# Placement of the second-half embedding load and transpose steps in the gated output phase

A Trainium2 kernel in Tile, reviewed for correctness before it was run.

## The reference

~~~python
import math
import jax, jax.numpy as jnp
from jax import lax
import numpy as np
D_MODEL = 2048
BATCH = 1
SEQ = 1024
DEPTH = 1
D_MIX = D_MODEL
POOL_WIDTH = D_MIX // 2
SSM_WIDTH = D_MIX - POOL_WIDTH
POOL_WINDOWS = (2, 4, 8, 16)
N_POOL_GROUPS = len(POOL_WINDOWS)
POOL_GROUP = POOL_WIDTH // N_POOL_GROUPS
SSM_GROUP = 16
N_SSM_GROUPS = SSM_WIDTH // SSM_GROUP
SSM_STATE = 64
PLE_DIM = 256
EPS = 1e-6
DT_MIN = 1e-3
DT_MAX = 1e-1
A_RE_MAX = -1e-4
kernel_name = "hybrid_pool_s5_parallel_heads"
def rmsnorm(x, gain):
    x32 = x.astype(jnp.float32)
    y = x32 * lax.rsqrt(jnp.mean(x32 * x32, axis=-1, keepdims=True) + EPS)
    return (y * gain.astype(jnp.float32)).astype(x.dtype)
def pool_mixer(u, w_pool, pool_scale):
    B, L, _ = u.shape
    ug = u.astype(jnp.float32).reshape(B, L, N_POOL_GROUPS, POOL_GROUP)
    t = jnp.arange(L)
    outs = []
    for g, w in enumerate(POOL_WINDOWS):
        v = ug[:, :, g]
        cs = jnp.cumsum(v, axis=1)
        lagged = jnp.pad(cs, ((0, 0), (w, 0), (0, 0)))[:, :L]
        count = jnp.minimum(t + 1, w).astype(jnp.float32)[None, :, None]
        outs.append((cs - lagged) / count - v)
    pooled = jnp.stack(outs, axis=2)
    mixed = jnp.einsum('blgc,gcd->blgd', pooled, w_pool.astype(jnp.float32))
    out = mixed.reshape(B, L, POOL_WIDTH) * pool_scale.astype(jnp.float32)
    return out.astype(u.dtype)
def _scan_combine(e1, e2):
    ar1, ai1, br1, bi1 = e1
    ar2, ai2, br2, bi2 = e2
    ar = ar2 * ar1 - ai2 * ai1
    ai = ar2 * ai1 + ai2 * ar1
    br = ar2 * br1 - ai2 * bi1 + br2
    bi = ar2 * bi1 + ai2 * br1 + bi2
    return (ar, ai, br, bi)
def ssm_mixer(u, a_re, a_im, log_dt, b_re, b_im, c_re, c_im, d_skip, w_glu):
    B, L, _ = u.shape
    f32 = jnp.float32
    u32 = u.astype(f32).reshape(B, L, N_SSM_GROUPS, SSM_GROUP)
    lam_re = jnp.minimum(a_re.astype(f32), A_RE_MAX)
    lam_im = a_im.astype(f32)
    dt = jnp.exp(log_dt.astype(f32))[:, None]
    mag = jnp.exp(lam_re * dt)
    ang = lam_im * dt
    ab_re = mag * jnp.cos(ang)
    ab_im = mag * jnp.sin(ang)
    den = lam_re * lam_re + lam_im * lam_im
    n_re = ab_re - 1.0
    n_im = ab_im
    q_re = (n_re * lam_re + n_im * lam_im) / den
    q_im = (n_im * lam_re - n_re * lam_im) / den
    br = b_re.astype(f32)
    bi = b_im.astype(f32)
    bb_re = q_re[..., None] * br - q_im[..., None] * bi
    bb_im = q_re[..., None] * bi + q_im[..., None] * br
    bu_re = jnp.einsum('blgc,gnc->blgn', u32, bb_re)
    bu_im = jnp.einsum('blgc,gnc->blgn', u32, bb_im)
    shp = (1, L, N_SSM_GROUPS, SSM_STATE)
    a_re_t = jnp.broadcast_to(ab_re[None, None], shp)
    a_im_t = jnp.broadcast_to(ab_im[None, None], shp)
    _, _, s_re, s_im = lax.associative_scan(
        _scan_combine, (a_re_t, a_im_t, bu_re, bu_im), axis=1)
    y = (jnp.einsum('blgn,gcn->blgc', s_re, c_re.astype(f32))
         - jnp.einsum('blgn,gcn->blgc', s_im, c_im.astype(f32))
         + d_skip.astype(f32).reshape(N_SSM_GROUPS, SSM_GROUP) * u32)
    y = y.reshape(B, L, SSM_WIDTH)
    g = jax.nn.gelu(y)
    hg = g @ w_glu.astype(f32)
    out = hg[..., :SSM_WIDTH] * jax.nn.sigmoid(hg[..., SSM_WIDTH:])
    return out.astype(u.dtype)
def setup_inputs(seed: int = 0) -> dict:
    key = jax.random.key(seed)
    ks = jax.random.split(key, 20)
    f32 = jnp.float32
    n = lambda k, shape, s: jax.random.normal(k, shape, f32) * s
    x = jax.random.normal(ks[0], (BATCH, SEQ, D_MODEL), f32)
    p = jax.random.normal(ks[1], (DEPTH, BATCH, SEQ, PLE_DIM), f32)
    norm_gain = 1.0 + n(ks[2], (DEPTH, D_MODEL), 0.02)
    w_in = n(ks[3], (DEPTH, D_MODEL, 2 * D_MIX), D_MODEL ** -0.5)
    w_pool = n(ks[4], (DEPTH, N_POOL_GROUPS, POOL_GROUP, POOL_GROUP), POOL_GROUP ** -0.5)
    pool_scale = 1.0 + n(ks[5], (DEPTH, POOL_WIDTH), 0.02)
    a_re = -0.5 + n(ks[6], (DEPTH, N_SSM_GROUPS, SSM_STATE), 0.01)
    a_im = (math.pi * jnp.arange(SSM_STATE, dtype=f32))[None, None, :] + n(
        ks[7], (DEPTH, N_SSM_GROUPS, SSM_STATE), 0.01)
    log_dt = jax.random.uniform(ks[8], (DEPTH, N_SSM_GROUPS), f32,
                                math.log(DT_MIN), math.log(DT_MAX))
    b_scale = (2.0 * SSM_GROUP) ** -0.5
    b_re = n(ks[9], (DEPTH, N_SSM_GROUPS, SSM_STATE, SSM_GROUP), b_scale)
    b_im = n(ks[10], (DEPTH, N_SSM_GROUPS, SSM_STATE, SSM_GROUP), b_scale)
    c_scale = SSM_STATE ** -0.5
    c_re = n(ks[11], (DEPTH, N_SSM_GROUPS, SSM_GROUP, SSM_STATE), c_scale)
    c_im = n(ks[12], (DEPTH, N_SSM_GROUPS, SSM_GROUP, SSM_STATE), c_scale)
    d_skip = n(ks[13], (DEPTH, SSM_WIDTH), 1.0)
    w_glu = n(ks[14], (DEPTH, SSM_WIDTH, 2 * SSM_WIDTH), SSM_WIDTH ** -0.5)
    w_out = n(ks[15], (DEPTH, D_MIX, D_MODEL), D_MIX ** -0.5)
    w_ple = n(ks[16], (DEPTH, PLE_DIM, D_MODEL), PLE_DIM ** -0.5)
    w_ple_gate = n(ks[17], (DEPTH, D_MODEL, D_MODEL), D_MODEL ** -0.5)
    final_gain = 1.0 + n(ks[18], (D_MODEL,), 0.02)
    return {"x": x, "p": p, "norm_gain": norm_gain, "w_in": w_in, "w_pool": w_pool,
            "pool_scale": pool_scale, "a_re": a_re, "a_im": a_im, "log_dt": log_dt,
            "b_re": b_re, "b_im": b_im, "c_re": c_re, "c_im": c_im, "d_skip": d_skip,
            "w_glu": w_glu, "w_out": w_out, "w_ple": w_ple, "w_ple_gate": w_ple_gate,
            "final_gain": final_gain}
def reference(x, p, norm_gain, w_in, w_pool, pool_scale, a_re, a_im, log_dt, b_re, b_im,
              c_re, c_im, d_skip, w_glu, w_out, w_ple, w_ple_gate, final_gain):
    h = x
    for i in range(DEPTH):
        hn = rmsnorm(h, norm_gain[i])
        proj = hn @ w_in[i]
        pool_in = proj[..., :POOL_WIDTH]
        pool_gate = proj[..., POOL_WIDTH:2 * POOL_WIDTH]
        ssm_in = proj[..., 2 * POOL_WIDTH:2 * POOL_WIDTH + SSM_WIDTH]
        ssm_gate = proj[..., 2 * POOL_WIDTH + SSM_WIDTH:]
        ya = pool_mixer(pool_in, w_pool[i], pool_scale[i]) * jax.nn.silu(pool_gate)
        yb = ssm_mixer(ssm_in, a_re[i], a_im[i], log_dt[i], b_re[i], b_im[i],
                       c_re[i], c_im[i], d_skip[i], w_glu[i]) * jax.nn.silu(ssm_gate)
        h = h + jnp.concatenate([ya, yb], axis=-1) @ w_out[i]
        h = h + (p[i] @ w_ple[i]) * jax.nn.sigmoid(h @ w_ple_gate[i])
    return rmsnorm(h, final_gain)
_drawn_inputs = setup_inputs
def setup_inputs(seed=0):
    import zlib
    import numpy as np
    out = dict(_drawn_inputs(seed))
    spreads = {}
    factors = {'norm_gain': 5.666,
     'pool_scale': 22.026,
     'a_re': 64.0,
     'a_im': 41.92,
     'log_dt': 42.184,
     'b_re': 58.896,
     'b_im': 58.88,
     'c_re': 59.28,
     'c_im': 58.264,
     'final_gain': 8.054,
     'p': 7.946,
     'w_ple': 7.938,
     'w_ple_gate': 8.0}
    for name, (base, spread) in spreads.items():
        noise = np.random.default_rng([zlib.crc32(name.encode()), seed]).standard_normal(out[name].shape)
        drawn = base * np.exp(spread * noise) if base else spread * noise
        out[name] = __import__('jax').numpy.asarray(drawn.astype(out[name].dtype))
    for name, factor in factors.items():
        out[name] = (out[name] * factor).astype(out[name].dtype)
    return out
~~~

## The kernel before

This version deadlocked:

~~~text
DeadlockException: Deadlock detected!
Tile aux_12937 (needed by I-12938, InstMatmult from kernel.py::924) is waiting for a slot of tag 'aux' (without tag= or offset=, a tile's tag is its name) of pool 'aux_p' (bufs=4); all of that tag's slots are held by aux_12897, aux_12901, aux_12905, aux_12909.
Tile raw_12975 (needed by I-12976, InstDMACopy from kernel.py::153) is waiting for a slot of tag 'raw' (without tag= or offset=, a tile's tag is its name) of pool 'r_p' (bufs=3); all of that tag's slots are held by raw_12913, raw_12931, raw_12957.
If the tiles on a line above must be live at the same time, raise bufs= for their tag or give some of them another tag.
  line 1119, in kernel: with _tile.TileContext(nc) as tc:
~~~

Parts that the change does not touch are left out, as marked.

~~~python
from contextlib import ExitStack
import concourse.bass as bass
import concourse.tile as tile
from concourse import mybir
from concourse._compat import with_exitstack
from concourse.masks import make_identity
F32 = mybir.dt.float32
F32R = mybir.dt.float32r
I32 = mybir.dt.int32
AF = mybir.ActivationFunctionType
ALU = mybir.AluOpType
PSUM = bass.MemoryType.PSUM
DRAM = bass.MemoryType.DRAM
P = 128
L = 1024
HT = 512
D = 2048
KD = D // P
W = 1024
KW = W // P
G = 64
N = 64
C = 16
T = 8
NC = L // T
EPS = 1e-6
A_RE_MAX = -1e-4
MAGIC = 12582912.0
NW = 6
@with_exitstack
def hybrid_trunk(ctx: ExitStack, tc: tile.TileContext, x, p, norm_gain, w_in, w_pool, pool_scale,
# ... lines 32 to 48 left out
    cst = ctx.enter_context(tc.tile_pool(name="cst", bufs=1))
    s_p = ctx.enter_context(tc.tile_pool(name="s_p", bufs=32))
    q_p = ctx.enter_context(tc.tile_pool(name="q_p", bufs=2))
    r_p = ctx.enter_context(tc.tile_pool(name="r_p", bufs=3))
    w_p = ctx.enter_context(tc.tile_pool(name="w_p", bufs=NW))
    st_p = ctx.enter_context(tc.tile_pool(name="st_p", bufs=11))
    mm_p = ctx.enter_context(tc.tile_pool(name="mm_p", bufs=4, space=PSUM))
    aux_p = ctx.enter_context(tc.tile_pool(name="aux_p", bufs=4, space=PSUM))
    dr = ctx.enter_context(tc.tile_pool(name="dr", bufs=1, space=DRAM))
    ctx.enter_context(tc.manual_schedule())
    xT_d = dr.tile([D, L], F32, name="xT_d")
    u_d = dr.tile([W, T, NC], F32, name="u_d")
    g_d = dr.tile([W, T, NC], F32, name="g_d")
    sg_d = dr.tile([W, L], F32, name="sg_d")
    pg_d = dr.tile([W, L], F32, name="pg_d")
    ya_d = dr.tile([W, L], F32, name="ya_d")
    h_d = dr.tile([D, L], F32, name="h_d")
    B_d = dr.tile([P, G, P], F32, name="B_d")
    L_d = dr.tile([P, G, P], F32, name="L_d")
    K_d = dr.tile([G * C * P + P], F32, name="K_d")
    def st(dt=F32, shape=(P, HT), name="st"):
        return st_p.tile(list(shape), dt, tag="st", name=name)
    def slot(name):
        return s_p.tile([P, 2, HT], F32R, tag="S", name=name)
    def aux(name="aux"):
        return aux_p.tile([P, HT], F32, tag="aux", name=name)
# ... lines 75 to 89 left out
    ident = cst.tile([P, P], F32, name="ident")
    make_identity(nc, ident)
    ones = cst.tile([P, P], F32, name="ones")
    dve.memset(ones, 1.0)
    inv = cst.tile([P, 16], F32, name="inv")
    for i in range(16):
        pool.memset(inv[:, i:i + 1], 1.0 / (i + 1))
    sgn = cst.tile([P, 2], F32, name="sgn")
# ... lines 98 to 101 left out
    mhalf = cst.tile([P, 4], F32, name="mhalf")
    pool.memset(mhalf, -0.5)
    AR = cst.tile([P, 64], F32, name="AR")
    AI = cst.tile([P, 64], F32, name="AI")
    AR2 = cst.tile([P, 64], F32, name="AR2")
    AI2 = cst.tile([P, 64], F32, name="AI2")
    tA = cst.tile([P, 64], F32, name="tA")
    tB = cst.tile([P, 64], F32, name="tB")
    dT = cst.tile([16, G], F32, name="dT")
    parT = cst.tile([P, 40], F32, name="parT")
    mask = cst.tile([P, T], F32, name="mask")
# ... lines 113 to 116 left out
    rstd = cst.tile([P, L], F32, tag="rs", name="rstd")
    ssq = cst.tile([P, 2, 4, 8], F32, name="ssq")
    rs4 = cst.tile([P, 2, 4], F32, name="rs4")
# ... lines 120 to 146 left out
    def load(c):
        ch = chunks[c]
        ch["raw"] = r_p.tile([P, 4, P], F32, tag="raw", name="raw")
# ... lines 150 to 153 left out
    def split(s):
# ... lines 155 to 162 left out
        w = w_p.tile([P, 2, 2, P], F32R, tag="w", name="w")
# ... lines 164 to 166 left out
    def split_wide(raw):
        hi, lo = (w_p.tile([P, 2, 2, P], F32R, tag="w", name="w").rearrange(
# ... lines 169 to 172 left out
    def run_mats(s):
# ... lines 174 to 185 left out
        for key, ks, start, stop in sd["mats"]:
            if start:
                banks[key] = mm_p.tile([P, HT], F32, tag="mm", name="mm")
# ... lines 189 to 194 left out
    SA = 4
# ... lines 196 to 235 left out
    def x_load(h, j):
        if h and j < 6:
            xq[h, j] = s_p.tile([P, 4, 256], F32, tag="S", name="xs")
        else:
            if j % 4 == 0 or (h and j == 6):
                xq["t"] = q_p.tile([P, 4, 4, 256], F32, tag="Q", name="xq")
# ... lines 242 to 301 left out
    ALLK = list(range(KD))
    def in_cols(col):
        return w_in[:, :, col * P:(col + 1) * P]
    NH = 3
# ... lines 306 to 338 left out
    def ss_prep():
        qa = q_p.tile([P, 4096], F32, tag="Q", name="qa")
        qb = q_p.tile([P, 4096], F32, tag="Q", name="qb")
        PR = qa[:, 0:576].rearrange("p (i g) -> p i g", i=9)
        PI = qa[:, 576:1152].rearrange("p (i g) -> p i g", i=9)
# ... lines 344 to 560 left out
    V = {}
# ... lines 562 to 564 left out
    def ss_v():
        for i in range(2):
            V[i] = q_p.tile([P, 64, 64], F32, tag="Q", name="V")
# ... lines 568 to 719 left out
    def pool_start(gi):
        pw_t["f", gi] = q_p.tile([P, 4, L], F32, tag="Q", name="pf")
# ... lines 722 to 729 left out
    def pool_win(gi, m):
# ... lines 731 to 749 left out
        if m == 0:
            pw_t["r", gi] = q_p.tile([P, 2, 2, L], F32R, tag="Q", name="pd")
# ... lines 752 to 832 left out
    GK = list(range(KW))
# ... lines 834 to 860 left out
    def ya_split(ct, h):
        t = yat.pop((ct, h))
        if h == 0:
            if ct % 4 == 0:
                yat["q", ct // 4] = q_p.tile([P, 4, 2, HT], F32R, tag="Q", name="yaq")
# ... lines 866 to 879 left out
        def post(h):
            b = banks.pop((("h", mb), h))
            t = xtl.pop((mb, h))
            tt(dve, t, b, t, ALU.add)
            store(h_d[mb * P:(mb + 1) * P, h * HT:(h + 1) * HT], t)
        return post
    YK = [("ya", k) for k in range(KW)] + [("yb", k) for k in range(KW)]
    def o_block(mb, halves):
        block(w_out[:, :, mb * P:(mb + 1) * P], YK, halves, lambda k: k, ("h", mb), h_post(mb))
        for h in halves:
            steps[-3]["pre"].append(lambda h=h: xt_load(mb, h))
    i_c = len(steps)
    for h in range(2):
        for mb in range(3):
            o_block(mb, (h,))
    for ct in range(KW):
        steps[i_c + 2 * ct]["pre"].append(lambda ct=ct: ya_load(ct, 1))
        steps[i_c + 2 * ct + 2]["pre"].append(lambda ct=ct: ya_split(ct, 1))
    for mb in range(3, KD - 3):
        o_block(mb, (0, 1))
    i_c2 = len(steps)
    for h in range(2):
        for mb in range(KD - 3, KD):
            o_block(mb, (h,))
    i_d = len(steps)
    hl = {}
    def h_load(k, h):
        hl[k, h] = st(name="hl")
        sp.dma_start(out=hl[k, h], in_=h_d[k * P:(k + 1) * P, h * HT:(h + 1) * HT])
    def h_split(k, h):
        t = hl.pop((k, h))
        sl = slot("h")
        acts[("h", k), h] = sl
        act.copy(out=sl[:, 0], in_=t)
        tt(dve, sl[:, 1], t, f(sl[:, 0]), ALU.subtract)
    def p_load(k, h):
        hl["p", k, h] = st(name="pl")
        sp.dma_start(out=hl["p", k, h].rearrange("q (t c) -> q t c", t=4),
                     in_=p[h * HT:(h + 1) * HT, k * P:(k + 1) * P].rearrange(
                         "(t q) c -> q t c", q=P))
    def p_proc(k, h):
        t = hl.pop(("p", k, h))
        b = aux()
        for i in range(4):
            pe.transpose(b[:, i * P:(i + 1) * P], t[:, i * P:(i + 1) * P], ident)
        sl = slot("p")
        acts[("p", k), h] = sl
        act.copy(out=sl[:, 0], in_=b)
        tt(dve, sl[:, 1], b, f(sl[:, 0]), ALU.subtract)
    fin = {}
    o4 = cst.tile([P, 2, 4], F32, name="o4")
    CG = 4
    GW = D // CG
    def fg_load():
        t = cst.tile([P, L], F32, tag="rs", name="fg")
        sp.dma_start(out=t, in_=final_gain[0:L].partition_broadcast(P))
        fin["fg"] = [t[:, 0:GW], t[:, GW:]] + [st(name="fg") for _ in range(2)]
        for i in range(2):
            sp.dma_start(out=fin["fg"][2 + i],
                         in_=final_gain[L + i * GW:L + (i + 1) * GW].partition_broadcast(P))
    def nat(h, tb):
        return fin["nat", h][tb // 2][:, tb % 2]
    def hs_pre(k, h):
        hs = st(name="hs")
        a = acts[("h", k), h]
        tt(pool, hs, f(a[:, 0]), f(a[:, 1]), ALU.add)
        fin["hs", k, h] = hs
    def back(k, h):
        if k == 0:
            fin["nat", h] = [q_p.tile([P, 2, D], F32, tag="Q", name="nat") for _ in range(2)]
        hs = fin.pop(("hs", k, h))
        if k % 4 == 0:
            fin["b"] = [aux("bk") for _ in range(4)]
        for tb in range(4):
            pe.transpose(fin["b"][tb][:, (k % 4) * P:(k % 4 + 1) * P],
                         hs[:, tb * P:(tb + 1) * P], ident)
    def back_copy(cg, h):
        for tb in range(4):
            o = nat(h, tb)[:, cg * GW:(cg + 1) * GW]
            if tb % 2:
                dve.tensor_copy(out=o, in_=fin["b"][tb])
            else:
                act.copy(out=o, in_=fin["b"][tb])
        del fin["b"]
    def join(cg, h, tb):
        s = st(name="sig")
        act.activation(out=s, in_=banks.pop(("dg", cg, h, tb)), func=AF.Sigmoid)
        tt(dve, s, banks.pop(("dp", cg, h, tb)), s, ALU.mult)
        o = nat(h, tb)[:, cg * GW:(cg + 1) * GW]
        tt(dve, o, s, o, ALU.add)
        act.activation(out=s, in_=o, func=AF.Square, accum_out=ssq[:, h, tb, cg:cg + 1])
        if not (h and cg == CG - 1):
            tt(pool, o, o, fin["fg"][cg], ALU.mult)
    def norm(h, tb):
        r = o4[:, h, tb:tb + 1]
        dve.tensor_reduce(out=r, in_=ssq[:, h, tb, 0:CG], axis=mybir.AxisListType.X, op=ALU.add)
        ts(dve, r, r, 1.0 / D, ALU.mult, EPS, ALU.add)
        tt(pool, r, r, mhalf[:, 0:1], ALU.pow)
        return r
    def final(h):
        for tb in range(4):
            r = norm(h, tb)
            yield
            for j in range(2):
                o = nat(h, tb)[:, j * 1024:(j + 1) * 1024]
                if j:
                    act.activation(out=o, in_=o, func=AF.Identity, scale=r)
                else:
                    ts(dve, o, o, r, ALU.mult)
            store(out[h * HT + tb * P:h * HT + (tb + 1) * P], nat(h, tb))
            yield
    def last(tb):
        h, n = 1, nat(1, tb)
        r = norm(h, tb)
        o = n[:, 3 * GW:]
        stt(o, o, r, fin["fg"][3], ALU.mult, ALU.mult)
        act.activation(out=n[:, 0:1024], in_=n[:, 0:1024], func=AF.Identity, scale=r)
        o = n[:, 2 * GW:3 * GW]
        ts(dve, o, o, r, ALU.mult)
        for j in range(2):
            sp.dma_start(out=out[HT + tb * P:HT + (tb + 1) * P, j * 1024:(j + 1) * 1024],
                         in_=n[:, j * 1024:(j + 1) * 1024])
    def wide(cg, h):
        return w_ple_gate[:, :, cg * GW:(cg + 1) * GW]
    def tok(tb):
        return slice(tb * P, (tb + 1) * P)
    def mm():
        return mm_p.tile([P, HT], F32, tag="mm", name="mm")
    def embed(cg, h):
        for k in range(2):
            wide_step(chunk(w_ple[:, k, cg * GW:(cg + 1) * GW], 4),
                      [(("dp", cg, h, tb), aux, (("p", k), h), tok(tb), None, k == 0, k == 1)
                       for tb in range(4)])
    for h in range(2):
        for cg in range(CG):
            s0 = len(steps)
            if h and cg == CG - 1:
                break
            for k in range(KD):
                wide_step(chunk(w_ple_gate[:, k, cg * GW:(cg + 1) * GW], 4),
                          [(("dg", cg, h, tb), mm, (("h", k), h), tok(tb), None, k == 0,
                            k == KD - 1) for tb in range(4)],
                          post=[lambda tb=tb, cg=cg, h=h: join(cg, h, tb) for tb in range(4)]
                          if k == KD - 1 else ())
                if k == 11:
                    embed(cg, h)
            at = s0 + (5 if h and cg == 0 else 1)
            for i in range(4):
                k = 4 * cg + i
                steps[at + i]["pre"].append(lambda k=k, h=h: hs_pre(k, h))
                steps[at + i + 1]["pre"].append(lambda k=k, h=h: back(k, h))
            steps[at + 5]["pre"].append(lambda cg=cg, h=h: back_copy(cg, h))
    i_e = len(steps)
    cg = CG - 1
    for tb in range(4):
        for c0 in range(0, KD, 4):
            wide_step(None, [(("dg", cg, 1, tb), mm, (("h", c0 + i), 1), tok(tb), ("wl", c0 + i),
                              c0 + i == 0, c0 + i == KD - 1) for i in range(4)],
                      post=[lambda tb=tb: join(cg, 1, tb), lambda tb=tb: last(tb)]
                      if tb and c0 == 12 else ())
        if tb == 0:
            embed(cg, 1)
            steps[-1]["post"].extend([lambda: join(cg, 1, 0), lambda: last(0)])
    for i in range(4):
        k = 4 * cg + i
        steps[i_e - 2 + i]["pre"].append(lambda k=k: hs_pre(k, 1))
        steps[i_e + i // 2]["pre"].append(lambda k=k: back(k, 1))
    steps[i_e + 2]["pre"].append(lambda: back_copy(cg, 1))
    wl = {}
    def wl_load(k):
        wl[k] = st(name="wlr")
        sp.dma_start(out=wl[k], in_=w_ple_gate[:, k, cg * GW:])
    def wl_split(k):
        raw = wl.pop(k)
        if k < 14:
            sl = slot("wl")
            hi, lo = sl[:, 0], sl[:, 1]
        elif k == 14:
            hi, lo = st(F32R, name="wlh"), st(F32R, name="wll")
        else:
            acts["wl", k] = split_wide(raw)
            return
        acts["wl", k] = hi, lo
        act.copy(out=hi, in_=raw)
        tt(dve, lo, raw, f(hi), ALU.subtract)
    i_d1 = i_d + 18 * CG
    for k in range(KD):
        at = i_d1 + 2 + 3 * k if k < 14 else i_d1 + 48 + 2 * (k - 14)
        steps[at]["pre"].append(lambda k=k: wl_load(k))
        steps[min(at + 3, i_e) if k < 15 else i_e]["pre"].append(lambda k=k: wl_split(k))
    steps[i_d + 6]["pre"].append(fg_load)
    steps[i_d1 + 1]["pre"].append(lambda: bg.append(final(0)))
    for k in range(2):
        steps[i_c2 + 4 * k]["pre"].append(lambda k=k: p_load(k, 0))
        steps[i_c2 + 4 * k + 3]["pre"].append(lambda k=k: p_proc(k, 0))
    for k in range(KD):
        at = i_c2 + 8 + k if k < 6 else i_c2 + 24 + 1 + k
        steps[at]["pre"].append(lambda k=k: h_load(k, 0))
        steps[at + 3]["pre"].append(lambda k=k: h_split(k, 0))
    for k in range(2):
        steps[i_d1 - 9 + 2 * k]["pre"].append(lambda k=k: p_load(k, 1))
        steps[i_d1 - 6 + 2 * k]["pre"].append(lambda k=k: p_proc(k, 1))
    for k in range(KD):
        at = i_d + 10 + 3 * k if k < 14 else i_d1 - 13 + (k - 14) * 2
        steps[at]["pre"].append(lambda k=k: h_load(k, 1))
        steps[at + 2]["pre"].append(lambda k=k: h_split(k, 1))
    for j in range(2):
        x_load(0, j)
    b0 = aux()
    pe.transpose(b0[:, 0:40], par, ident[0:40, 0:40])
    pe.transpose(b0[:, 40:48], mk, ident[0:T, 0:T])
    dve.tensor_copy(out=parT, in_=b0[:, 0:40])
    dve.tensor_copy(out=mask, in_=b0[:, 40:48])
    emit_loads()
    for j in range(2, 8):
        x_load(0, j)
    for s in range(len(steps)):
        emit(s)
    assert not bg, "state-space work left over"
    emit_stores(True)
_INS = ["x", "p", "norm_gain", "w_in", "w_pool", "pool_scale", "a_re", "a_im", "log_dt", "b_re",
        "b_im", "c_re", "c_im", "d_skip", "w_glu", "w_out", "w_ple", "w_ple_gate", "final_gain"]
_OUTS = [((1, 1024, 2048), "float32")]
def kernel(**inputs):
    import numpy as _np
    import concourse.bacc as _bacc
    import concourse.tile as _tile
    from concourse import mybir as _mybir
    from concourse.bass_utils import run_bass_kernel_spmd as _run
    nc = _bacc.Bacc("TRN2", target_bir_lowering=False, num_devices=1)
    arrays, args = {}, []
    for name in _INS:
        a = _np.ascontiguousarray(inputs[name])
        arrays[f"in_{name}_dram"] = a
        args.append(nc.dram_tensor(f"in_{name}_dram", a.shape, _mybir.dt.from_np(a.dtype),
                                   kind="ExternalInput").ap())
    for i, (shape, dtype) in enumerate(_OUTS):
        dt = _mybir.dt.from_np(_np.dtype(dtype))
        args.append(nc.dram_tensor(f"out_{i}_dram", shape, dt, kind="ExternalOutput").ap())
    with _tile.TileContext(nc) as tc:
        hybrid_trunk(tc, *args)
    r = _run(nc, [arrays], core_ids=[0])
    got = tuple(r.results[0][f"out_{i}_dram"] for i in range(len(_OUTS)))
    return got[0]
~~~

## The change

The last phase multiplies the hidden state by `w_ple_gate` and the embedding `p` by `w_ple`, one half of the tokens at a time. Embedding tiles for the second half are loaded, transposed through an `aux` PSUM bank and split into high and low parts while the first half is still running. The change issues these loads and transposes five steps earlier. The transposes then fall between the back-transposes of the last column group, which use all four `aux` banks, and that group's embedding product, which uses all four again.

~~~diff
--- before.py
+++ after.py
@@ -1076,10 +1076,10 @@
         at = i_c2 + 8 + k if k < 6 else i_c2 + 24 + 1 + k
         steps[at]["pre"].append(lambda k=k: h_load(k, 0))
         steps[at + 3]["pre"].append(lambda k=k: h_split(k, 0))
     for k in range(2):
-        steps[i_d1 - 9 + 2 * k]["pre"].append(lambda k=k: p_load(k, 1))
-        steps[i_d1 - 6 + 2 * k]["pre"].append(lambda k=k: p_proc(k, 1))
+        steps[i_d1 - 14 + 2 * k]["pre"].append(lambda k=k: p_load(k, 1))
+        steps[i_d1 - 11 + 2 * k]["pre"].append(lambda k=k: p_proc(k, 1))
     for k in range(KD):
         at = i_d + 10 + 3 * k if k < 14 else i_d1 - 13 + (k - 14) * 2
         steps[at]["pre"].append(lambda k=k: h_load(k, 1))
         steps[at + 2]["pre"].append(lambda k=k: h_split(k, 1))
~~~

## The check

The check is the build for the chip, then a run in the instruction-level simulator with its race detector on. The run must end, and the outputs must be finite and agree with the reference within bounds. The ways it can end:

A. it passes
B. a data race: two accesses to the same memory (SBUF, PSUM or DRAM) that nothing orders, a PSUM bank conflict among them
C. a semaphore race: a wait that different increments can meet, or an increment or clear that is not ordered with a wait and can change what the wait sees
D. deadlock or hang: instructions wait on each other for ever, whether the build finds the cycle, the simulator stops, or the run times out
E. NaN or inf turns up in an output or on the way
F. wrong values: finite, but they differ from the reference by more than the check allows
G. a read of memory that was never written or still holds another tile's data, or an access out of bounds
H. the build refuses the kernel: no space, an operand or instruction that the hardware rules do not allow, or a check of the builder such as low-precision accumulation
I. the chip stops the program with an error

## The review, before the run

**Step arithmetic.** Each column group has 16 `wide_step` calls plus two from `embed`, which is inserted after `k == 11`, so 18 steps. This agrees with `i_d1 = i_d + 18 * CG`. The last group of half 0 starts at s0 = i_d1-18. Its `embed` is at i_d1-6 and i_d1-5, and its `join` posts follow i_d1-1. The deadlock report confirms the layout. The four holders are spaced by four ids (one tile, three matmuls), so they are the `dp` banks. The waiting tile sits in the next step, where the old `p_proc(1,1)` ran at i_d1-4.

**PSUM `aux`, 4 banks (least trusted before the change).** In that group, `back` allocates four banks at i_d1-16 and adds transposes up to i_d1-13. `back_copy` drains them in the pre list of i_d1-12. The new `p_proc(0,1)` runs at i_d1-11 and `p_proc(1,1)` at i_d1-9. Each takes one bank and drains it at once with `act.copy` and a DVE subtract. `embed` takes its four banks at i_d1-6, so no window overlaps. Half 0 uses of `p_proc` are untouched.

**Tag `S`, 32 slots.** Half 0 holds 16 `h` and 2 `p` slots. `h_split(k,1)` for k < 14 ends at i_d+51 = i_d1-21, which makes exactly 32. At the pre list of i_d1-11, steps k = 0..6 of the last group have run, so seven `h` slots are free. The demand is one `p` and `h_split(14,1)`. At i_d1-9 nine are free in total, against four taken. Later, 16 `h`, 2 `p` and 14 `wl` slots again make 32, once half 0 is gone.

**Tag `st`, 11 slots.** Two `fg` tiles stay live. At i_d1-14 there are also two `hs` tiles and one `pl`. At i_d1-11 there are two `pl` and two `hl`. The peak is about six. Near i_e it is two `fg`, `wlh`, `wll`, one `wlr`, two `hs` and one `sig`, which is eight.

**Order of loads and uses.** `p_load` is at -14 and -12, `p_proc` three steps later each. The second-half `p` slots are first read by `embed(0,1)` at i_d1+12. The source is the input `p`, so no DRAM hazard is added.

**Program past the old deadlock, not scheduled before:**
- `aux` in half 1: group 0 holds back-transpose banks from i_d1+6 to i_d1+10 and `embed` starts at +12. Groups 1 and 2 use s0+2 to s0+6, after the preceding joins. In the tail, `back` is at i_e and i_e+1, `back_copy` at i_e+2 and `embed` at i_e+4.
- `mm`, 4 banks: four `dg` banks are popped by `join` before the next group starts. The tail opens one bank per `tb`.
- `w`, 6 slots: `split_wide` for `wl` 15 keeps two from i_e. The two embed chunks need at most four, and steps i_e to i_e+3 have none of their own.
- `Q`, 2 slots: `nat` for half 1 is first written by `back_copy` at i_d1+10. `final(0)` starts at i_d1+1 and needs eight advances, including its stores. At one per step this ends about i_d1+8 or +9. The margin depends on `emit` and `emit_stores`, which are not shown. This place now deserves the least trust.

**Races.** All tiles are pool tiles and `h_d` is a DRAM tile, so Tile generates the waits. The transposes use banks separate from the open `mm` groups. The Trainium skill's "PSUM — Partial Sum Buffer" limits a `first_mm` clear to one bank, so those sums survive.

**Shapes and operands.** Unchanged. The deadlock was raised at the TileContext exit, so tracing, the builder's trace-time checks and `assert not bg` had already succeeded.

**Numerics.** Operands and arithmetic are the same, and only the issue position moves. In `join`, squares are taken before the gain multiply. `norm` reads four written columns of `ssq`. `last` scales every column range once by `r`. The state-space part is not visible, but the change does not touch it.

Chances: A 78%, B 3%, C 1%, D 9%, E 1%, F 5%, G 1%, H 1%, I 1%.

Forecast: A.

## The result

The version passed the check.

## Why

The earlier run decides the cause. Its message names `pe.transpose` in `p_proc` (counting printed lines puts it at kernel.py::924). That line waits for `aux`.

**Code order in the deadlock.**
- The last group of half 0 starts at i_d1-18. Twelve `wide_step` calls come first, so `embed(3, 0)` fills i_d1-6 and i_d1-5.
- Its `k == 0` step first writes four `aux` banks: 12897, 12901, 12905 and 12909, each a tile and, by the spacing, three matmuls.
- The `raw` ids 12913 and 12931 are 18 apart, as are 12957 and 12975. The gap from 12931 to 12957 is 26, and the extra eight are one `p_proc`: two tiles, four transposes, a copy and a subtract.
- So one full step lies between the step that opened the banks and 12937. That is `p_proc(1, 1)` at i_d1-4.

The holders come first and the waiter second. The banks are freed by `tt(dve, s, banks.pop(("dp", cg, h, tb)), s, ALU.mult)` in `join`, after the `dg` matmuls of i_d1-4 to i_d1-1. On the tensor engine those follow the waiting transposes, so neither side moves. The wait on `raw` fits a consequence: later loads pile up behind blocked work. The message alone does not prove that.

**Why the new place holds.**
- `back` opens four banks at i_d1-16 and writes them until i_d1-13. `back_copy` drains them at i_d1-12.
- `steps[i_d1 - 11 + 2 * k]` puts the two `p_proc` calls at i_d1-11 and i_d1-9. Each takes one bank and releases it by its own `act.copy(out=sl[:, 0], in_=b)` and the subtract after it, which wait for nothing in a later step.
- `embed` opens its banks at i_d1-6, after both.

**The margin.** Take the pre list to run in append order before the step's matmuls; `emit` is not printed. Then the usable places between those two holds run from i_d1-12, behind `back_copy`, to i_d1-6. With two steps between the calls, a shift of two to six steps fits; five was used. At seven, the first call would fall at i_d1-13. There it would wait for banks whose `back_copy` comes later, while that `back_copy` queues on ACT and DVE behind the call's own `act.copy` and subtract, which need the waiting transposes (not run). A shift of one leaves `p_proc(1, 1)` at i_d1-5, inside the hold (not run).

**Slots of tag `S`.** Half 0 holds 16 `h` and 2 `p`; 14 early `h_split(k, 1)` make 32. By i_d1-11, steps k = 0 to 6 of the last group have used up seven `h` slots. The `p` slots and the two last `h` slots need four by i_d1-9. Moving the calls ahead of the group's first matmuls would ask for a 33rd slot (not run).

**The loads.** `p_load` stays three steps ahead of `p_proc` and reads input `p`, so it adds no DRAM ordering. Its `st` tile is read by transposes that Tile orders behind the DMA.

**Half 1.** `nat` of half 1 is first written at i_d1+10, while `final(0)` begins at i_d1+1 and must free both `Q` slots. The pass shows that this does not deadlock. How many steps are spare depends on lines not printed.

The passing run covers the whole check, but it does not isolate which shift sizes would also do.

## On a chip

A simulator pass leaves open how the chip's real timing and activation tables behave; no chip run is shown. The Trainium skill's "ScalarE: Activation LUTs" gives Sigmoid a table budget of 40 ULP and says such results are not fp32-exact. Whether the simulator models those tables is not shown.

## The review in hindsight

The review was right, and the step that decided it was the bank count: `back` until i_d1-13, `back_copy` at i_d1-12, the moved `p_proc` at i_d1-11 and i_d1-9, `embed` at i_d1-6. It also used the deadlock message to confirm the step layout, which closed the question of whether `embed` sits where it was assumed to.

One detail is loose: "The waiting tile sits in the next step". The ids show a whole step, 12913 to 12931, between the step that opened the banks and the waiter, so it is the second step after. The place it names, i_d1-4, is nevertheless correct.

It did not spell out why waiting there was for ever, namely that the freeing `join` needs `dg` matmuls queued behind the transposes. Its remaining doubt, the `Q` slots against `final(0)`, rested on lines left out and was fairly marked as such. The run settled it in favour of the kernel.

## What to carry to other kernels

When a short user of a PSUM tag is slotted into a step schedule, list the steps during which every long user holds all slots, and place the short one only in a gap. For each slot it may wait on, ask whether the instruction that frees that slot, or anything it depends on, is queued on any engine behind the waiter or behind work that needs the waiter. The gaps between tile numbers in a deadlock message can tell which call is waiting. After such a move, recount the other tags the moved code takes, here `S` and `st`.
